# A change to a kernel

A Trainium2 kernel in raw Bass. Each change is traced through the code before it is run; then its result is given, and at the end why.

## The inputs

From the reference program:

~~~python
D_MODEL = 1024
BATCH = 1
SEQ = 256
DEPTH = 1
HEAD_DIM = 64
N_HEADS_MOBA = 8
N_HEADS_RWKV = 8
W_MOBA = N_HEADS_MOBA * HEAD_DIM
W_RWKV = N_HEADS_RWKV * HEAD_DIM
MOBA_BLOCK = 256
MOBA_TOPK = 3
Q_CHUNK = 32
NUM_BUCKETS = 32
MAX_DISTANCE = 1024
D_FF = 2816
DECAY_LORA = 64
AAA_LORA = 64
GATE_LORA = 160
RMS_EPS = 1e-6
GN_EPS = HEAD_DIM * 1e-5
IN_COLS = 3 * W_MOBA + 3 * W_RWKV + 2 * D_MODEL
kernel_name = "hybrid_moba_rwkv7_macaron"
_drawn_inputs = setup_inputs
def setup_inputs(seed: int = 0) -> dict:
    key = jax.random.key(seed)
    ks = iter(jax.random.split(key, 48))
    L, D = DEPTH, D_MODEL
    nrm = lambda shape, s: s * jax.random.normal(next(ks), shape, jnp.float32)
    uni = lambda shape, lo, hi: jax.random.uniform(next(ks), shape, jnp.float32, lo, hi)
    return {
        "x": jax.random.normal(next(ks), (BATCH, SEQ, D), jnp.float32),
        "rel_bias": nrm((NUM_BUCKETS, N_HEADS_MOBA), 0.1),
        "norm_ffn1": 1.0 + nrm((L, D), 0.05),
        "ffn1_gate": _dense(next(ks), (L, D, D_FF), D),
        "ffn1_up": _dense(next(ks), (L, D, D_FF), D),
        "ffn1_down": _dense(next(ks), (L, D_FF, D), D_FF),
        "norm_mix": 1.0 + nrm((L, D), 0.05),
        "w_in": _dense(next(ks), (L, D, IN_COLS), D),
        "mix_rkv": uni((L, 3, W_RWKV), 0.0, 1.0),
        "mix_wag": uni((L, 3, D), 0.0, 1.0),
        "w_lora_a": _dense(next(ks), (L, D, DECAY_LORA), D),
        "w_lora_b": _dense(next(ks), (L, DECAY_LORA, W_RWKV), DECAY_LORA, 0.1),
        "w0": uni((L, W_RWKV), -6.5, -1.5),
        "a_lora_a": _dense(next(ks), (L, D, AAA_LORA), D),
        "a_lora_b": _dense(next(ks), (L, AAA_LORA, W_RWKV), AAA_LORA, 0.1),
        "a0": nrm((L, W_RWKV), 0.1),
        "g_lora_a": _dense(next(ks), (L, D, GATE_LORA), D),
        "g_lora_b": _dense(next(ks), (L, GATE_LORA, W_RWKV), GATE_LORA),
        "k_k": 0.85 + nrm((L, W_RWKV), 0.05),
        "k_a": 1.0 + nrm((L, W_RWKV), 0.05),
        "r_k": nrm((L, N_HEADS_RWKV, HEAD_DIM), 0.1),
        "ln_x_w": 1.0 + nrm((L, W_RWKV), 0.05),
        "ln_x_b": nrm((L, W_RWKV), 0.02),
        "proj_a": _dense(next(ks), (L, W_MOBA, D), W_MOBA),
        "proj_b": _dense(next(ks), (L, W_RWKV, D), W_RWKV),
        "w_out": _dense(next(ks), (L, D, D), D),
        "norm_ffn2": 1.0 + nrm((L, D), 0.05),
        "ffn2_gate": _dense(next(ks), (L, D, D_FF), D),
        "ffn2_up": _dense(next(ks), (L, D, D_FF), D),
        "ffn2_down": _dense(next(ks), (L, D_FF, D), D_FF),
        "norm_final": 1.0 + nrm((D,), 0.05),
    }
def setup_inputs(seed=0):
    import zlib
    import numpy as np
    out = dict(_drawn_inputs(seed))
    spreads = {}
    factors = {'rel_bias': 6.669,
     'w_lora_a': 8.0,
     'w_lora_b': 8.0,
     'a_lora_a': 4.762,
     'a_lora_b': 4.783,
     'a0': 4.563,
     'k_k': 5.559,
     'k_a': 3.994,
     'ln_x_w': 4.118,
     'ln_x_b': 8.0,
     'norm_ffn2': 2.935}
    for name, (base, spread) in spreads.items():
        noise = np.random.default_rng([zlib.crc32(name.encode()), seed]).standard_normal(out[name].shape)
        drawn = base * np.exp(spread * noise) if base else spread * noise
        out[name] = __import__('jax').numpy.asarray(drawn.astype(out[name].dtype))
    for name, factor in factors.items():
        out[name] = (out[name] * factor).astype(out[name].dtype)
    return out
~~~

## The kernel

This version passes the check below. Parts that the changes do not touch are left out, as marked.

~~~python
from contextlib import ExitStack
import concourse.bass as bass
from concourse import mybir
import numpy as np
F32 = mybir.dt.float32
F32R = mybir.dt.float32r
ALU = mybir.AluOpType
ACT = mybir.ActivationFunctionType
P = 128
T = 256
D = 1024
KD = D // P
FF = 2816
FT = FF // P
W = 256
H = 8
HD = 64
WM = H * HD
HT = WM // P
C = 64
NCH = T // C
DL, AL, GL = 64, 64, 160
NB, MAXD = 32, 1024
# ... lines 24 to 30 stand in the diff
N_DOWN1 = N_FFN1 + 2 * FF // W
N_RKV = N_DOWN1 + NDOWN
# ... lines 33 to 35 left out
N_PROJ = N_GATE + 2 * D // W
N_OUT = N_PROJ + D // W
# ... lines 38 to 40 left out
VECS = {}
# ... lines 42 to 44 left out
    VECS[_name] = (sum(c for _, c in VECS.values()), _cols)
NVEC = sum(c for _, c in VECS.values())
# ... lines 47 to 51 left out
C_NEG = C_HOT + 384
C_ALL = C_NEG + 384
def shape_constants():
# ... lines 55 to 76 left out
    bucket = np.where(n < exact, n, np.minimum(large, NB - 1))
    c[:NB, C_HOT:C_HOT + 384] = np.arange(NB)[:, None] == bucket[None, :]
# ... lines 79 to 91 stand in the diff
ab_ready v_ready kc_ready
s_done logits negmax exp_done prob_ready pt_done pt_ready pv_done ya_hi ya_lo
# ... lines 94 to 101 left out
def trunk(nc, A, consts, out):
    bias_dram = nc.dram_tensor("bias_rows", (H, 384), F32, kind="Internal").ap()
    with ExitStack() as ctx:
        def sb(name, shape, dt=F32, scope=ctx):
            return scope.enter_context(nc.sbuf_tensor(name, shape, dt))
        sg = {n: ctx.enter_context(nc.semaphore(n)) for n in SIGNALS}
        w_landed = [ctx.enter_context(nc.semaphore(f"w_landed{i}")) for i in range(2)]
        bank = [ctx.enter_context(nc.psum_tensor(f"bank{i}", [P, 512], F32)) for i in range(8)]
        raw = [sb(f"w_raw{i}", [P, KD, W]) for i in range(2)]
        whi = [sb(f"w_hi{i}", [P, KD, W], F32R) for i in range(2)]
        wlo = [sb(f"w_lo{i}", [P, KD, W], F32R) for i in range(2)]
# ... lines 113 to 131 stand in the diff
            hlo_f = sb("hlo_f", [P, KD, T], F32R, scope=sc)
            silu = sb("silu", [P, 2, T], scope=sc)
            prod = sb("prod", [P, 2, T], scope=sc)
# ... lines 135 to 140 stand in the diff
            r = mb("r", [P, HT, T])
            k = mb("k", [P, HT, T])
# ... lines 143 to 149 left out
            AR = mb("AR", [P, 2, HT, T])
            kt = mb("kt", [P, HT, T])
            gg = mb("gg", [P, HT, T])
            gates = mb("gates", [P, 2 * KD, T])
# ... lines 154 to 158 left out
            xa0, xa1 = gates[:, 0:KD], gates[:, KD:2 * KD]
            diff = AR[:, :, :, :].rearrange("p a j t -> p (a j) t")
# ... lines 161 to 163 left out
            with ExitStack() as sc:
                h_m = mb("h_m", [P, KD, T + 1], scope=sc)
                hhi_m = mb("hhi_m", [P, KD, T], F32R, scope=sc)
                hlo_m = mb("hlo_m", [P, KD, T], F32R, scope=sc)
                rkv = mb("rkv", [P, 3 * HT, T + 1], scope=sc)
# ... lines 169 to 175 left out
                flat = aa[:].rearrange("p j t -> p (j t)")
# ... lines 177 to 179 left out
                flat = gg[:].rearrange("p j t -> p (j t)")
                lgB0, lgB1 = flat[:, 0:WM], flat[0:GL - P, WM:2 * WM]
                qk = mb("qk", [P, 2 * HT, T], scope=sc)
                va = mb("va", [P, 2, WM], scope=sc)
# ... lines 184 to 189 left out
            with ExitStack() as sc:
# ... lines 191 to 193 left out
                NR = mb("NR", [P, H, 2, P], scope=sc)
                KK = mb("KK", [P, H, 2, P], scope=sc)
# ... lines 196 to 200 left out
                AX = mb("AX", [P, 2, H, P], scope=sc)
                AS = IU
            with ExitStack() as sc:
                ybhi = mb("ybhi", [P, HT, T], F32R, scope=sc)
                yblo = mb("yblo", [P, HT, T], F32R, scope=sc)
                pa = mb("pa", [P, 2, T], scope=sc)
# ... lines 207 to 212 stand in the diff
        up_w = [A["ffn1_up"][0].rearrange("(c p) f -> p c f", p=P),
# ... lines 214 to 224 left out
        def _(sp):
            def load(n, half, slot, src, kts=KD, first=0):
# ... lines 227 to 236 stand in the diff
                    load(2 * i + base + 1, None, 1, up_w[f][:, :, bass.ts(i, W)])
                with sp.Fori(0, D // W // 2) as jp:
                    for t in range(6):
                        k0 = sum(KS[:t % 3])
                        load(6 * jp + (down + t), None, t % 2,
                             down_w[f][:, k0:k0 + KS[t % 3], bass.ds(jp * (2 * W) + (t // 3) * W, W)], KS[t % 3])
                if f == 0:
# ... lines 244 to 254 left out
                    with sp.Fori(0, D // W // 2) as i:
                        for s in range(2):
                            cols = bass.ds(i * (2 * W) + s * W, W)
                            sp.wait_ge(sg["lo_ready"], 2 * i + N_PROJ + s - 1)
                            sp.dma_start(raw[s][:, 0:HT], proj_w[0][:, :, cols]).then_inc(w_landed[s], 16)
                            sp.dma_start(raw[s][:, HT:2 * HT], proj_w[1][:, :, cols]).then_inc(w_landed[s], 16)
# ... lines 261 to 285 stand in the diff
            for t, name in ((lwB, "w_lora_b"), (laB, "a_lora_b")):
                pool.dma_start(t, A[name][0]).then_inc(sg["lora_in"], 16)
            pool.dma_start(lgB0, A["g_lora_b"][0][0:P]).then_inc(sg["lora_in"], 16)
            pool.dma_start(lgB1, A["g_lora_b"][0][P:GL]).then_inc(sg["lora_in"], 16)
            nc.gpsimd.memset(one[:], 0.0).then_inc(sg["pads_zero"], 1)
            nc.gpsimd.memset(dec[:, :, 0:1], 0.0).then_inc(sg["pads_zero"], 1)
# ... lines 292 to 298 stand in the diff
                for c in range(KD):
                    nc.gpsimd.tensor_scalar(dst[:, c], diff[:, c], v("mix_wag", which * KD + c), None,
                                            ALU.mult).then_inc(signal, 1)
# ... lines 302 to 313 stand in the diff
                act.wait_ge(w_landed[slot], 16 * half)
                if not isinstance(n, int) or n >= 2:
                    act.wait_ge(sg["multiplied"], n - 1)
# ... lines 317 to 382 stand in the diff
            act.wait_ge(sg["ta_done"], 1)
            nc.scalar.activation(tas[:], bank[3][0:AL, 0:T], ACT.Copy).then_inc(sg["ta_ready"], 1)
# ... lines 385 to 393 left out
            nc.scalar.activation(dec[:, :, 1:C + 1], tmp[:].rearrange("p j (q c) -> p (j q) c", c=C), ACT.Exp,
# ... lines 395 to 406 stand in the diff
                    act.wait_ge(sg["decay_ready"], 1)
                    nc.scalar.activation(tmp[:], kkn[:], ACT.Square).then_inc(sg["kk_sq"], 1)
# ... lines 409 to 412 left out
                if c == 9:
                    act.wait_ge(sg["kk_ss"], 1)
                    for j in range(2):
                        nc.scalar.activation(tmp[:, 2 * j:2 * j + 2],
                                             bank[2 + j][:].rearrange("p (m t) -> p m t", m=2),
                                             ACT.Sqrt).then_inc(sg["kk_norm"], 1)
                if c == 10:
                    act.wait_ge(sg["g_done"], 1)
                    for j in range(2):
# ... lines 422 to 427 stand in the diff
                                     ACT.Copy).then_inc(sg["bias_ready"], 1)
# ... lines 429 to 445 left out
            for q in range(4):
                act.wait_ge(sg["vt_done"], 2 * q + 1)
                arr = (vt, None, bct, kct)[q]
                dst = AX[:, 0, :, 0:HD] if arr is None else arr[:, 0].rearrange("p (h n) -> p h n", n=HD)
# ... lines 450 to 479 left out
            nc.scalar.activation(ybhi[:], kt[:], ACT.Copy).then_inc(sg["yb_hi"], 1)
            for c in range(4):
                act.wait_ge(sg["merged"], c + 1)
# ... lines 483 to 498 stand in the diff
            def link(ins):
                chain[0] += 1
                ins.then_inc(sg["dve_chain"], 1)
                dve.wait_ge(sg["dve_chain"], chain[0])
            def lo(n, slot, kts=KD):
# ... lines 504 to 531 stand in the diff
                                            hid_hi[:, bass.ds(i * 2, 2)].bitcast(F32),
# ... lines 533 to 577 stand in the diff
                link(nc.vector.tensor_tensor(kt[:], src[:, :, 0:T], src[:, :, 1:T + 1], ALU.subtract))
                for j in range(HT):
                    last = nc.vector.scalar_tensor_tensor(out=dst[:, j], in0=kt[:, j], scalar=v("mix_rkv", which * HT + j),
                                                          in1=src[:, j, 1:T + 1], op0=ALU.mult, op1=ALU.add)
# ... lines 582 to 589 stand in the diff
                    shift_mix(1, k, 4)
# ... lines 591 to 682 left out
            for J in range(2):
# ... lines 684 to 722 left out
                for c in range(2):
                    src = bank[6 + c][:].rearrange("p (a j n) -> p a j n", a=2, j=HT)
# ... lines 725 to 753 left out
            dve.wait_ge(sg["g_ready"], 2)
# ... lines 755 to 760 stand in the diff
                link(nc.vector.tensor_tensor(pa[:], gates[:, 2 * c:2 * c + 2], bank2(b), ALU.mult))
                link(nc.vector.tensor_tensor(mg[:, 2 * c:2 * c + 2], gates[:, KD + 2 * c:KD + 2 * c + 2], bank2(b + 1),
                                             ALU.mult))
                nc.vector.tensor_tensor(mg[:, 2 * c:2 * c + 2], mg[:, 2 * c:2 * c + 2], pa[:],
                                        ALU.add).then_inc(sg["merged"], 1)
                dve.wait_ge(sg["m_hi"], c + 1)
                nc.vector.tensor_tensor(mlo[:, 2 * c:2 * c + 2], mg[:, 2 * c:2 * c + 2],
# ... lines 768 to 786 stand in the diff
            def part(dst, lhsT, rhs, start=False):
                return mm(dst, lhsT, rhs, start=start, stop=True, skip_group_check=True)
            def three(dst, slot, k_, cols, xh, xl, start, stop):
# ... lines 790 to 815 stand in the diff
                with pe.Fori(1, NG) as i:
                    chunk(i, 0)
                    chunk(i, 1)
                with pe.Fori(0, D // W // 2) as jp:
                    for t in range(6):
# ... lines 821 to 827 stand in the diff
                            for c in range(KS[part_]):
                                last = three(bank[2 + m][:, 0:T], s, c, slice(m * P, (m + 1) * P),
                                             hid_hi[:, k0 + c], hid_lo[:, k0 + c],
                                             k0 + c == 0, k0 + c == FT - 1)
# ... lines 832 to 840 stand in the diff
                                                   x_tok[:, j, (2 * q + c) * P:(2 * q + c + 1) * P], ident)
# ... lines 842 to 852 stand in the diff
                    pe.wait_ge(sg["mix_taken"], c - 1)
                columns(bank[s], s, hhi_m, hlo_m, q).then_inc(sg["multiplied"], 1)
# ... lines 855 to 862 left out
                return last
# ... lines 864 to 870 stand in the diff
                last = part(bank[6 + j // 2][:, (j % 2) * T:(j % 2 + 1) * T], lwB[:, j * P:(j + 1) * P], tws[:],
# ... lines 872 to 891 left out
            for j in range(HT):
                dst = bank[4 + j // 2][:, (j % 2) * T:(j % 2 + 1) * T]
# ... lines 894 to 1079 left out
            for c in range(4):
                pe.wait_ge(sg["lo_ready"], N_OUT + c + 1)
# ... lines 1082 to 1096 stand in the diff
        "ffn2_down", "norm_final")
def kernel(**inputs):
# ... lines 1099 to 1107 left out
    consts = nc.dram_tensor("in_consts", (P, C_ALL), F32, kind="ExternalInput").ap()
# ... lines 1109 to 1112 left out
~~~

## The check

Each version is built for the chip and then run in the instruction-level simulator with its race detector on. The run must end, and the outputs must be finite and agree with the reference within bounds. A version can fail by a data race, a semaphore race, a deadlock, NaN or inf, wrong values, a read of memory that it has not written, or a refusal by the build. The simulator fills memory that was never written with NaN and refuses most reads of bytes that still belong to an earlier tile.

## Change 1, to the kernel above

~~~diff
--- before.py
+++ after.py
@@ -24,7 +24,7 @@
 RMS_EPS = 1e-6
 GN_EPS = HD * 1e-5
 NEG = -1e30
-KS = (8, 8, 6)
+KS = (7, 7, 8)
 NDOWN = len(KS) * D // W
 EXP_HALF = float(np.exp(-0.5))
 N_FFN1 = 0
@@ -79,13 +79,13 @@
     c[:H, C_NEG:C_NEG + 384] = np.where(dist < 0, NEG, 0.0)[None, :]
     return c
 SIGNALS = """
-x_in vec_in const_in vecT x_T x_loaded vec_ready
+x_in0 x_in1 vec_in ident_in const_in vecT x_T x_loaded vec_ready
 hi_ready lo_ready multiplied
-squares mean_sq rms_ready rstd_ready h_ready hhi_ready hlo_ready
-silu_done hid_prod hid_hi hid_lo down_first x_ffn_even x_ffn_odd
+sq_one sq_sum mean_sq rms_ready rstd_ready gained hhi_ready hlo_ready h_ready
+gate_taken up_taken silu_done hid_prod hid_hi hid_lo down_first x_ffn_even x_ffn_odd
 bias_row bias_row_sb bias_out bias_in bias_flip bias_ready
 lora_in pads_zero h_diff xw_ready xa_ready xg_ready
-mix_taken
+mix_taken gate_sigmoid
 tw_done ta_done tg_done tw_ready ta_ready tg_ready
 z_done a_done g_done sig_w a_ready g_ready decay_ready scan_inputs
 dve_chain kk_sq_in kk_sq kk_ss kk_norm rkk_ready rkk_sum bonus_done
@@ -113,19 +113,17 @@
         x = sb("x", [P, KD, T])
         cst = sb("cst", [P, C_ALL])
         vec = sb("vec", [P, NVEC])
-        rms = sb("rms", [P, T])
-        rstd = sb("rstd", [P, T])
+        sq = sb("sq", [P, 2, T])
+        sqsum = sb("sqsum", [P, 2, T])
+        rstd = sb("rstd", [P, T + 2])
         bias_sb = sb("bias_sb", [H, 384])
         idle = sb("idle", [P, 2])
         def mat(name):
             return cst[:, CCOL[name]:CCOL[name] + P]
         ident, flip = mat("ident"), mat("flip")
+        rstd2 = rstd[:, 0:T].unsqueeze(1).to_broadcast([P, 2, T])
         def v(name, i):
             return vec[:, VECS[name][0] + i:VECS[name][0] + i + 1]
-        with ExitStack() as sc:
-            x_tok = sb("x_tok", [P, 2, D], scope=sc)
-            vec_rows = sb("vec_rows", [NVEC, P], scope=sc)
-            rel = sb("rel", [NB, H], scope=sc)
         with ExitStack() as sc:
             h_f = sb("h_f", [P, KD, T], scope=sc)
             hhi_f = sb("hhi_f", [P, KD, T], F32R, scope=sc)
@@ -135,6 +133,9 @@
             hid_hi = sb("hid_hi_t", [P, FT, T], F32R, scope=sc)
             hid_lo = sb("hid_lo_t", [P, FT, T], F32R, scope=sc)
             out_tok = sb("out_tok", [P, 2, D], scope=sc)
+            x_tok = sb("x_tok", [P, 2, D], scope=sc)
+            vec_rows = sb("vec_rows", [NVEC, P], scope=sc)
+            rel = sb("rel", [NB, H], scope=sc)
         with ExitStack() as mix:
             def mb(name, shape, dt=F32, scope=mix):
                 return sb(name, shape, dt, scope)
@@ -207,6 +208,8 @@
                 mg = mb("mg", [P, KD, T], scope=sc)
                 mhi = mb("mhi", [P, KD, T], F32R, scope=sc)
                 mlo = mb("mlo", [P, KD, T], F32R, scope=sc)
+        h_m1 = h_m[:, :, 1:T + 1]
+        FINAL = ((0, 1), (5, 6))
         yy = r
         gate_w = [A["ffn1_gate"][0].rearrange("(c p) f -> p c f", p=P),
                   A["ffn2_gate"][0].rearrange("(c p) f -> p c f", p=P)]
@@ -227,10 +230,15 @@
                 if not isinstance(n, int) or n >= 2:
                     sp.wait_ge(sg["lo_ready"], n - 1)
                 sp.dma_start(raw[slot][:, first:first + kts], src).then_inc(w_landed[slot], 16)
-            sp.dma_start(x_tok[:], A["x"][0].rearrange("(j p) d -> p j d", p=P)).then_inc(sg["x_in"], 16)
-            sp.dma_start(cst[:], consts).then_inc(sg["const_in"], 16)
+            xs = A["x"][0].rearrange("(j p) d -> p j d", p=P)
+            sp.dma_start(cst[:, 0:P], consts[:, 0:P]).then_inc(sg["ident_in"], 16)
+            for half in range(2):
+                ds = slice(half * D // 2, (half + 1) * D // 2)
+                sp.dma_start(x_tok[:, :, ds], xs[:, :, ds]).then_inc(sg[f"x_in{half}"], 16)
             for f, base, down in FFN:
                 load(base, base // 2, 0, gate_w[f][:, :, 0:W])
+                if f == 0:
+                    sp.dma_start(cst[:, P:C_ALL], consts[:, P:C_ALL]).then_inc(sg["const_in"], 16)
                 load(base + 1, base // 2, 1, up_w[f][:, :, 0:W])
                 with sp.Fori(1, NG) as i:
                     load(2 * i + base, None, 0, gate_w[f][:, :, bass.ts(i, W)])
@@ -261,25 +269,36 @@
                     with sp.Fori(0, D // W // 2) as i:
                         for s in range(2):
                             load(2 * i + N_OUT + s, None, s, w_out[:, :, bass.ds(i * (2 * W) + s * W, W)])
-            sp.wait_ge(sg["final_copied"], 2)
-            sp.wait_ge(sg["final_copied_act"], 2)
-            sp.dma_start(out[0].rearrange("(j p) d -> p j d", p=P), out_tok[:]).then_inc(sg["out_stored"], 16)
-            sp.wait_ge(sg["out_stored"], 16)
+            os = out[0].rearrange("(j p) d -> p j d", p=P)
+            for g in range(2):
+                for j in range(2):
+                    sp.wait_ge((sg["final_copied"], sg["final_copied_act"])[j], g + 1)
+                    ds = slice(g * D // 2, (g + 1) * D // 2)
+                    sp.dma_start(os[:, j, ds], out_tok[:, j, ds]).then_inc(sg["out_stored"], 16)
+            sp.wait_ge(sg["out_stored"], 4 * 16)
         def landings(n):
             return n // 2 + 1 + max(0, min(n // 2, N_OUT // 2 - 1) - N_PROJ // 2 + 1)
         EXTRA2 = landings(N_FFN2) - (N_FFN2 // 2 + 1)
         @block.gpsimd
         def _(pool):
-            row = 0
-            for name, (at, cols) in VECS.items():
-                src = A[name]
-                flat = {1: "d -> d", 2: "l d -> (l d)", 3: "l a d -> (l a d)"}[len(src.shape)]
-                src = (src if len(src.shape) == 1 else src.rearrange(flat)).rearrange("(c p) -> c p", p=P)
-                pool.dma_start(vec_rows[at:at + cols, :], src).then_inc(sg["vec_in"], 16)
-            pool.dma_start(rel[:], A["rel_bias"]).then_inc(sg["vec_in"], 16)
+            def squares(q, signal, first, step):
+                for c in range(4):
+                    pool.wait_ge(signal, first + c * step)
+                    pair = x[:, 2 * c:2 * c + 2]
+                    if c == 0:
+                        if q:
+                            pool.wait_ge(sg["mean_sq"], q)
+                        nc.gpsimd.tensor_tensor(sqsum[:], pair, pair, ALU.mult).then_inc(sg["sq_sum"], 1)
+                    else:
+                        pool.wait_ge(sg["sq_sum"], 4 * q + c)
+                        nc.gpsimd.tensor_tensor(sq[:], pair, pair, ALU.mult).then_inc(sg["sq_one"], 1)
+                        pool.wait_ge(sg["sq_one"], 3 * q + c)
+                        nc.gpsimd.tensor_tensor(sqsum[:], sqsum[:], sq[:], ALU.add).then_inc(sg["sq_sum"], 1)
+            squares(0, sg["x_loaded"], 1, 1)
             pool.wait_ge(sg["bias_row_sb"], 1)
             pool.dma_start(bias_dram, bias_sb[:]).then_inc(sg["bias_out"], 16)
             pool.wait_ge(sg["bias_out"], 16)
+            squares(1, sg["x_ffn_odd"], 2, 1)
             pool.wait_ge(sg["x_ffn_odd"], 1 + KD // 2)
             for t, name in ((lwA, "w_lora_a"), (laA, "a_lora_a"), (lgA[:], "g_lora_a")):
                 pool.dma_start(t, A[name][0].rearrange("(c p) n -> p c n", p=P)).then_inc(sg["lora_in"], 16)
@@ -292,7 +311,7 @@
             nc.gpsimd.memset(rkv[:, :, 0:1], 0.0).then_inc(sg["pads_zero"], 1)
             pool.wait_ge(sg["pads_zero"], 3)
             nc.gpsimd.memset(one[:, :, 0:1], 1.0).then_inc(sg["pads_zero"], 1)
-            pool.wait_ge(sg["h_ready"], 2 * KD)
+            pool.wait_ge(sg["h_ready"], 1)
             nc.gpsimd.tensor_tensor(diff, h_m[:, :, 0:T], h_m[:, :, 1:T + 1], ALU.subtract).then_inc(sg["h_diff"], 1)
             pool.wait_ge(sg["h_diff"], 1)
             def mixed(which, dst, signal):
@@ -302,12 +321,13 @@
                 pool.wait_ge(signal, KD)
                 nc.gpsimd.tensor_tensor(dst, dst, h_m[:, :, 1:T + 1], ALU.add).then_inc(signal, 1)
             mixed(0, xa0, sg["xw_ready"])
-            mixed(1, xa1, sg["xa_ready"])
             pool.wait_ge(sg["tw_done"], 1)
             mixed(2, xa0, sg["xg_ready"])
             pool.wait_ge(sg["multiplied"], N_PROJ)
             pool.wait_ge(sg["xg_ready"], KD + 1)
             pool.dma_start(bias_w[:], bass.AP(bias_dram.tensor, 0, [[1, P], [384, H], [1, T]])).then_inc(sg["bias_in"], 16)
+            squares(2, sg["x_mix"], 1, 1)
+            squares(3, sg["x_ffn_odd"], 2 + KD // 2, 1)
         @block.scalar
         def _(act):
             def hi(n, half, slot, kts=KD):
@@ -317,66 +337,60 @@
                 nc.scalar.activation(whi[slot][:, 0:kts], raw[slot][:, 0:kts], ACT.Copy).then_inc(sg["hi_ready"], 1)
             def hi_at(n, kts=KD):
                 hi(n, landings(n), n % 2, kts)
-            def norm(q, h, hview, split=None):
-                for j in range(4):
-                    nc.scalar.activation(hview[:, 2 * j:2 * j + 2], x[:, 2 * j:2 * j + 2],
-                                         ACT.Square).then_inc(sg["squares"], 1)
+            def rms_root(q, cols=slice(0, T + 2)):
                 act.wait_ge(sg["mean_sq"], q + 1)
-                nc.scalar.activation(rms[:], bank[4][:, 0:T], ACT.Sqrt,
+                nc.scalar.activation(rstd[:, cols], bank[4][:, cols], ACT.Sqrt,
                                      bias=cst[:, C_EPS:C_EPS + 1]).then_inc(sg["rms_ready"], 1)
-                if split is not None:
-                    for j in range(4):
-                        act.wait_ge(sg["h_ready"], q * KD + 2 * j + 2)
-                        nc.scalar.activation(split[:, 2 * j:2 * j + 2], hview[:, 2 * j:2 * j + 2],
-                                             ACT.Copy).then_inc(sg["hhi_ready"], 1)
+            def h_hi(q, j, src, dst):
+                act.wait_ge(sg["gained"], q * KD + 2 * j + 2)
+                nc.scalar.activation(dst[:, 2 * j:2 * j + 2], src[:, 2 * j:2 * j + 2],
+                                     ACT.Copy).then_inc(sg["hhi_ready"], 1)
             def ffn(f, base, down):
                 extra = EXTRA2 if f else 0
                 g0 = NG * f
                 def body(i, nexts):
-                    act.wait_ge(sg["multiplied"], i * 2 + (base + 1))
-                    if not isinstance(i, int) or i + g0 > 0:
-                        act.wait_ge(sg["hid_prod"], i + g0)
-                    nc.scalar.activation(silu[:], bank[0][:], ACT.Silu).then_inc(sg["silu_done"], 1)
+                    act.wait_ge(sg["gate_taken"], i + (g0 + 1))
+                    nc.scalar.activation(silu[:], silu[:], ACT.Silu).then_inc(sg["silu_done"], 1)
                     nexts[0]()
                     nexts[1]()
                     act.wait_ge(sg["hid_prod"], i + (g0 + 1))
                     nc.scalar.activation(hid_hi[:, bass.ds(i * 2, 2)], prod[:], ACT.Copy).then_inc(sg["hid_hi"], 1)
                 def nexts(i):
                     return [lambda s=s: hi(2 * i + (base + 2 + s), i + (base // 2 + 2 + extra), s) for s in range(2)]
+                rms_root(2 * f)
                 body(0, nexts(0))
                 with act.Fori(1, NG - 1) as i:
                     body(i, nexts(i))
                 body(NG - 1, [lambda s=s: hi(down + s, down // 2 + 1 + extra, s) for s in range(2)])
-                def down_pair(jp, steps):
-                    for t in range(2, 2 + steps):
-                        hi(6 * jp + (down + t), 3 * jp + (down // 2 + t // 2 + 1 + extra), t % 2, KS[t % 3])
-                if f == 0:
-                    with act.Fori(0, 2) as jp:
-                        down_pair(jp, 6)
-                else:
-                    down_pair(0, 6)
-                    down_pair(1, 4)
-            act.wait_ge(sg["vecT"], 1)
-            nc.scalar.activation(vec[:], bank[7][:, 0:NVEC], ACT.Copy).then_inc(sg["vec_ready"], 1)
+                for s in range(NDOWN):
+                    if s == NDOWN - 1 and f == 0:
+                        h_hi(1, 3, h_m1, hhi_m)
+                    if s + 2 < NDOWN:
+                        hi(down + s + 2, (down + s + 2) // 2 + 1 + extra, s % 2, KS[(s + 2) % 3])
+                    elif f == 0:
+                        hi(down + s + 2, (down + s + 2) // 2 + 1, s % 2)
+                    if s % 3 == 2 and s < NDOWN - 1 and f == 0:
+                        h_hi(1, s // 3, h_m1, hhi_m)
+            for name, (at, cols) in VECS.items():
+                src = A[name]
+                flat = {1: "d -> d", 2: "l d -> (l d)", 3: "l a d -> (l a d)"}[len(src.shape)]
+                src = (src if len(src.shape) == 1 else src.rearrange(flat)).rearrange("(c p) -> c p", p=P)
+                act.dma_start(vec_rows[at:at + cols, :], src).then_inc(sg["vec_in"], 16)
+            act.dma_start(rel[:], A["rel_bias"]).then_inc(sg["vec_in"], 16)
             for q in range(4):
                 act.wait_ge(sg["x_T"], q + 1)
                 nc.scalar.activation(x[:, 2 * q:2 * q + 2], bank[q][:].rearrange("p (c t) -> p c t", c=2),
                                      ACT.Copy).then_inc(sg["x_loaded"], 1)
-            act.wait_ge(sg["x_loaded"], 4)
-            norm(0, h_f, h_f, hhi_f)
+            act.wait_ge(sg["vecT"], 1)
+            nc.scalar.activation(vec[:], bank[7][:, 0:NVEC], ACT.Copy).then_inc(sg["vec_ready"], 1)
             hi_at(0)
+            for j in range(4):
+                h_hi(0, j, h_f, hhi_f)
             hi_at(1)
             ffn(0, N_FFN1, N_DOWN1)
-            act.wait_ge(sg["x_ffn_odd"], 1 + KD // 2)
-            norm(1, h_m, h_m[:, :, 1:T + 1], hhi_m)
-            def take(c, slot, dst, func=ACT.Copy, scale=1.0):
-                act.wait_ge(sg["multiplied"], N_RKV + c + 1)
-                nc.scalar.activation(dst, bank[slot][:].rearrange("p (m t) -> p m t", m=2), func,
-                                     scale=scale).then_inc(sg["mix_taken"], 1)
             n = N_RKV
-            act.wait_ge(sg["pads_zero"], 4)
+            rms_root(1)
             for c in range(6):
-                take(c, c % 2, rkv[:, 2 * c:2 * c + 2, 1:T + 1])
                 hi_at(n + c + 2)
             act.wait_ge(sg["tw_done"], 1)
             nc.scalar.activation(tws[:], bank[2][0:DL, 0:T], ACT.Tanh).then_inc(sg["tw_ready"], 1)
@@ -395,12 +409,6 @@
                                  scale=-EXP_HALF).then_inc(sg["decay_ready"], 1)
             for c in range(6, 20):
                 n = N_RKV + c
-                if c < 10:
-                    take(c, c % 2, qk[:, 2 * (c - 6):2 * (c - 6) + 2], scale=HD ** -0.5 if c < 8 else 1.0)
-                elif c < 12:
-                    take(c, c % 2, va[:, :, (c - 10) * W:(c - 9) * W])
-                else:
-                    take(c, c % 2, gates[:, 2 * (c - 12):2 * (c - 12) + 2], ACT.Sigmoid)
                 hi_at(n + 2)
                 if c == 7:
                     act.wait_ge(sg["kk_sq_in"], 1)
@@ -422,6 +430,10 @@
                         nc.scalar.activation(gg[:, 2 * j:2 * j + 2],
                                              bank[4 + j][:].rearrange("p (m t) -> p m t", m=2),
                                              ACT.Copy).then_inc(sg["g_ready"], 1)
+                if c >= 12:
+                    act.wait_ge(sg["mix_taken"], c + 1)
+                    gate = gates[:, 2 * (c - 12):2 * (c - 12) + 2]
+                    nc.scalar.activation(gate, gate, ACT.Sigmoid).then_inc(sg["gate_sigmoid"], 1)
             act.wait_ge(sg["bias_flip"], 1)
             for q in range(4):
                 nc.scalar.activation(bias[:, 2 * q:2 * q + 2], bank[2 + q][:].rearrange("p (h t) -> p h t", h=2),
@@ -483,16 +495,18 @@
                 nc.scalar.activation(mhi[:, 2 * c:2 * c + 2], mg[:, 2 * c:2 * c + 2], ACT.Copy).then_inc(sg["m_hi"], 1)
                 hi_at(N_PROJ + c + 2)
             for c in range(4):
+                if c == 3:
+                    h_hi(2, c, h_f, hhi_f)
                 hi_at(N_OUT + c + 2)
-            act.wait_ge(sg["x_mix"], 4)
-            norm(2, h_f, h_f, hhi_f)
+                if c < 3:
+                    h_hi(2, c, h_f, hhi_f)
             ffn(1, N_FFN2, N_DOWN2)
-            act.wait_ge(sg["x_ffn_odd"], 1 + KD)
-            norm(3, h_f, h_f)
-            for q in (1, 3):
-                act.wait_ge(sg["final_T"], q + 1)
-                nc.scalar.activation(out_tok[:, q // 2, (q % 2) * 512:(q % 2 + 1) * 512], bank[q][:],
-                                     ACT.Copy).then_inc(sg["final_copied_act"], 1)
+            rms_root(3, slice(T, T + 2))
+            act.wait_ge(sg["rstd_ready"], 4)
+            act.wait_ge(sg["final_T"], 2)
+            for g in range(2):
+                nc.scalar.activation(out_tok[:, 1, g * 512:(g + 1) * 512], bank[FINAL[g][1]][:], ACT.Identity,
+                                     scale=rstd[:, T + 1:T + 2]).then_inc(sg["final_copied_act"], 1)
         @block.vector
         def _(dve):
             chain = [0]
@@ -504,28 +518,36 @@
                 dve.wait_ge(sg["hi_ready"], n + 1)
                 nc.vector.tensor_tensor(wlo[slot][:, 0:kts], raw[slot][:, 0:kts],
                                         whi[slot][:, 0:kts].bitcast(F32), ALU.subtract).then_inc(sg["lo_ready"], 1)
-            def norm(q, gain, hview, split=None):
+            GAINS = ("norm_ffn1", "norm_mix", "norm_ffn2", "norm_final")
+            def gain(q, j, dst):
+                for m in range(2):
+                    nc.vector.tensor_scalar(dst[:, 2 * j + m], x[:, 2 * j + m], v(GAINS[q], 2 * j + m), None,
+                                            ALU.mult).then_inc(sg["gained"], 1)
+            def h_lo(q, j, src, hh, hl):
+                dve.wait_ge(sg["hhi_ready"], 4 * q + j + 1)
+                nc.vector.tensor_tensor(hl[:, 2 * j:2 * j + 2], src[:, 2 * j:2 * j + 2],
+                                        hh[:, 2 * j:2 * j + 2].bitcast(F32), ALU.subtract).then_inc(sg["hlo_ready"], 1)
+            def inverse_rms(q, cols=slice(0, T + 2)):
                 dve.wait_ge(sg["rms_ready"], q + 1)
-                link(nc.vector.reciprocal(rstd[:], rms[:]))
-                for c in range(KD):
-                    nc.vector.scalar_tensor_tensor(out=hview[:, c], in0=x[:, c], scalar=v(gain, c), in1=rstd[:],
-                                                   op0=ALU.mult, op1=ALU.mult).then_inc(sg["h_ready"], 1)
-                if split is not None:
-                    for j in range(4):
-                        dve.wait_ge(sg["hhi_ready"], 4 * q + j + 1)
-                        nc.vector.tensor_tensor(split[1][:, 2 * j:2 * j + 2], hview[:, 2 * j:2 * j + 2],
-                                                split[0][:, 2 * j:2 * j + 2].bitcast(F32),
-                                                ALU.subtract).then_inc(sg["hlo_ready"], 1)
+                nc.vector.reciprocal(rstd[:, cols], rstd[:, cols]).then_inc(sg["rstd_ready"], 1)
+                dve.wait_ge(sg["rstd_ready"], q + 1)
             def ffn(f, base, down):
                 g0 = NG * f
                 def body(i, nexts):
+                    dve.wait_ge(sg["multiplied"], i * 2 + (base + 1))
+                    if not isinstance(i, int) or i + g0 > 0:
+                        dve.wait_ge(sg["hid_prod"], i + g0)
+                    nc.vector.tensor_tensor(silu[:], bank[0][:].rearrange("p (m t) -> p m t", m=2), rstd2,
+                                            ALU.mult).then_inc(sg["gate_taken"], 1)
                     nexts[0]()
                     dve.wait_ge(sg["multiplied"], i * 2 + (base + 2))
-                    dve.wait_ge(sg["silu_done"], i + (g0 + 1))
                     if not isinstance(i, int) or i + g0 > 0:
                         dve.wait_ge(sg["hid_lo"], i + g0)
-                    nc.vector.tensor_tensor(prod[:], silu[:], bank[1][:].rearrange("p (m t) -> p m t", m=2),
-                                            ALU.mult).then_inc(sg["hid_prod"], 1)
+                    nc.vector.tensor_tensor(prod[:], bank[1][:].rearrange("p (m t) -> p m t", m=2), rstd2,
+                                            ALU.mult).then_inc(sg["up_taken"], 1)
+                    dve.wait_ge(sg["up_taken"], i + (g0 + 1))
+                    dve.wait_ge(sg["silu_done"], i + (g0 + 1))
+                    nc.vector.tensor_tensor(prod[:], silu[:], prod[:], ALU.mult).then_inc(sg["hid_prod"], 1)
                     nexts[1]()
                     dve.wait_ge(sg["hid_hi"], i + (g0 + 1))
                     nc.vector.tensor_tensor(hid_lo[:, bass.ds(i * 2, 2)], prod[:],
@@ -533,45 +555,66 @@
                                             ALU.subtract).then_inc(sg["hid_lo"], 1)
                 def nexts(i):
                     return [lambda s=s: lo(2 * i + (base + 2 + s), s) for s in range(2)]
+                inverse_rms(2 * f)
                 body(0, nexts(0))
                 with dve.Fori(1, NG - 1) as i:
                     body(i, nexts(i))
                 body(NG - 1, [lambda s=s: lo(down + s, s) for s in range(2)])
-                def add_down(jp, half, m):
-                    if m == 0:
-                        dve.wait_ge(sg["down_first"], 2 * jp + (half + f * (D // W) + 1))
-                    else:
-                        dve.wait_ge(sg["multiplied"], 6 * jp + (down + 3 * half + 3))
-                    xt = x[:, bass.ds(4 * jp + (2 * half + m), 1)].rearrange("p a t -> p (a t)")
-                    nc.vector.scalar_tensor_tensor(out=xt, in0=bank[2 + m][:, 0:T], scalar=0.5, in1=xt,
-                                                   op0=ALU.mult, op1=ALU.add)\
-                        .then_inc((sg["x_ffn_even"], sg["x_ffn_odd"])[m], 1)
-                def down_pair(jp, steps):
-                    for t in range(6):
-                        if t < steps:
-                            lo(6 * jp + (down + t + 2), t % 2, KS[(t + 2) % 3])
-                        if t % 3 == 1:
-                            add_down(jp, t // 3, 0)
-                            add_down(jp, t // 3, 1)
-                if f == 0:
-                    with dve.Fori(0, 2) as jp:
-                        down_pair(jp, 6)
-                else:
-                    down_pair(0, 6)
-                    down_pair(1, 4)
+                q, hv = 2 * f + 1, (h_m1, h_f)[f]
+                for s in range(NDOWN):
+                    j = s // 3
+                    if s == NDOWN - 1 and f == 0:
+                        h_lo(q, j, hv, hhi_m, hlo_m)
+                    if s + 2 < NDOWN or f == 0:
+                        lo(down + s + 2, s % 2, KS[(s + 2) % 3] if s + 2 < NDOWN else KD)
+                    if s % 3 == 1:
+                        for m in range(2):
+                            if m == 0:
+                                dve.wait_ge(sg["down_first"], j + f * (D // W) + 1)
+                            else:
+                                dve.wait_ge(sg["multiplied"], down + 3 * j + 3)
+                            nc.vector.scalar_tensor_tensor(out=x[:, 2 * j + m], in0=bank[2 + m][:, 0:T], scalar=0.5,
+                                                           in1=x[:, 2 * j + m], op0=ALU.mult, op1=ALU.add)\
+                                .then_inc((sg["x_ffn_even"], sg["x_ffn_odd"])[m], 1)
+                        for signal in ("x_ffn_even", "x_ffn_odd"):
+                            dve.wait_ge(sg[signal], j + f * (D // W) + 2)
+                        gain(q, j, hv)
+                    if s % 3 == 2 and s < NDOWN - 1 and f == 0:
+                        h_lo(q, j, hv, hhi_m, hlo_m)
             nc.vector.memset(idle[:, 0:1], 0.0).then_inc(sg["x_ffn_even"], 1)
             nc.vector.memset(idle[:, 1:2], 0.0).then_inc(sg["x_ffn_odd"], 1)
+            dve.wait_ge(sg["vec_ready"], 1)
+            for j in range(4):
+                dve.wait_ge(sg["x_loaded"], j + 1)
+                gain(0, j, h_f)
+            lo(0, 0)
+            for j in range(4):
+                h_lo(0, j, h_f, hhi_f, hlo_f)
             dve.wait_ge(sg["bias_row"], 1)
             nc.vector.tensor_tensor(bias_sb[:], bank[6][0:H, 0:384], cst[0:H, C_NEG:C_NEG + 384],
                                     ALU.add).then_inc(sg["bias_row_sb"], 1)
-            dve.wait_ge(sg["vec_ready"], 1)
-            norm(0, "norm_ffn1", h_f, (hhi_f, hlo_f))
-            lo(0, 0)
             lo(1, 1)
             ffn(0, N_FFN1, N_DOWN1)
-            dve.wait_ge(sg["x_ffn_odd"], 1 + KD // 2)
             link(nc.vector.memset(h_m[:, :, 0:1], 0.0))
-            norm(1, "norm_mix", h_m[:, :, 1:T + 1], (hhi_m, hlo_m))
+            inverse_rms(1)
+            dve.wait_ge(sg["hlo_ready"], 8)
+            nc.vector.tensor_tensor(h_m1, h_m1, rstd[:, 0:T].unsqueeze(1).to_broadcast([P, KD, T]),
+                                    ALU.mult).then_inc(sg["h_ready"], 1)
+            def take(c):
+                dve.wait_ge(sg["multiplied"], N_RKV + c + 1)
+                src = bank[c % 2][:].rearrange("p (m t) -> p m t", m=2)
+                if c in (10, 11):
+                    for j in range(2):
+                        last = nc.vector.tensor_scalar(va[:, j, (c - 10) * W:(c - 9) * W], src[:, j],
+                                                       rstd[:, T + j:T + j + 1], None, ALU.mult)
+                elif c in (6, 7):
+                    last = nc.vector.scalar_tensor_tensor(out=qk[:, 2 * (c - 6):2 * (c - 6) + 2], in0=src,
+                                                          scalar=HD ** -0.5, in1=rstd2, op0=ALU.mult, op1=ALU.mult)
+                else:
+                    dst = (rkv[:, 2 * c:2 * c + 2, 1:T + 1] if c < 6 else qk[:, 2 * (c - 6):2 * (c - 6) + 2] if c < 10
+                           else gates[:, 2 * (c - 12):2 * (c - 12) + 2])
+                    last = nc.vector.tensor_tensor(dst, src, rstd2, ALU.mult)
+                last.then_inc(sg["mix_taken"], 1)
             def shift_mix(which, dst, chunk):
                 dve.wait_ge(sg["mix_taken"], chunk)
                 src = rkv[:, which * HT:(which + 1) * HT]
@@ -582,8 +625,16 @@
                 link(last)
             view = lambda t: t[:].rearrange("p j (q c) -> p (j q) c", c=C)
             bank2 = lambda i: bank[i][:].rearrange("p (m t) -> p m t", m=2)
+            dve.wait_ge(sg["pads_zero"], 4)
             for c in range(20):
+                take(c)
                 lo(N_RKV + c + 2, c % 2)
+                if c == 2:
+                    dve.wait_ge(sg["h_diff"], 1)
+                    for i in range(KD):
+                        nc.vector.scalar_tensor_tensor(out=xa1[:, i], in0=diff[:, i], scalar=v("mix_wag", KD + i),
+                                                       in1=h_m1[:, i], op0=ALU.mult,
+                                                       op1=ALU.add).then_inc(sg["xa_ready"], 1)
                 if c == 1:
                     shift_mix(0, r, 2)
                 if c == 3:
@@ -755,6 +806,7 @@
             nc.vector.tensor_tensor(kt[:], yy[:], gg[:], ALU.mult).then_inc(sg["yb_ready"], 1)
             dve.wait_ge(sg["yb_hi"], 1)
             nc.vector.tensor_tensor(yblo[:], kt[:], ybhi[:].bitcast(F32), ALU.subtract).then_inc(sg["yb_lo"], 1)
+            dve.wait_ge(sg["gate_sigmoid"], 8)
             for c in range(4):
                 dve.wait_ge(sg["multiplied"], N_PROJ + c + 1)
                 b = 2 * (c % 2)
@@ -768,19 +820,22 @@
                                         mhi[:, 2 * c:2 * c + 2].bitcast(F32), ALU.subtract).then_inc(sg["m_lo"], 1)
                 lo(N_PROJ + c + 2, c % 2)
             for c in range(4):
-                lo(N_OUT + c + 2, c % 2)
                 dve.wait_ge(sg["multiplied"], N_OUT + c + 1)
                 nc.vector.tensor_tensor(x[:, 2 * c:2 * c + 2], x[:, 2 * c:2 * c + 2], bank2(4 + c % 2),
                                         ALU.add).then_inc(sg["x_mix"], 1)
-            dve.wait_ge(sg["x_mix"], 4)
-            norm(2, "norm_ffn2", h_f, (hhi_f, hlo_f))
+                dve.wait_ge(sg["x_mix"], c + 1)
+                gain(2, c, h_f)
+                if c == 3:
+                    h_lo(2, c, h_f, hhi_f, hlo_f)
+                lo(N_OUT + c + 2, c % 2)
+                if c < 3:
+                    h_lo(2, c, h_f, hhi_f, hlo_f)
             ffn(1, N_FFN2, N_DOWN2)
-            dve.wait_ge(sg["x_ffn_odd"], 1 + KD)
-            norm(3, "norm_final", h_f)
-            for q in (0, 2):
-                dve.wait_ge(sg["final_T"], q + 1)
-                nc.vector.tensor_copy(out_tok[:, q // 2, (q % 2) * 512:(q % 2 + 1) * 512], bank[q][:])\
-                    .then_inc(sg["final_copied"], 1)
+            inverse_rms(3, slice(T, T + 2))
+            dve.wait_ge(sg["final_T"], 2)
+            for g in range(2):
+                nc.vector.tensor_scalar(out_tok[:, 0, g * 512:(g + 1) * 512], bank[FINAL[g][0]][:],
+                                        rstd[:, T:T + 1], None, ALU.mult).then_inc(sg["final_copied"], 1)
         @block.tensor
         def _(pe):
             mm = nc.tensor.matmul
@@ -790,26 +845,32 @@
                 mm(dst, whi[slot][:, k_, cols], xl, start=start, stop=False)
                 mm(dst, wlo[slot][:, k_, cols], xh, start=False, stop=False)
                 return mm(dst, whi[slot][:, k_, cols], xh, start=False, stop=stop)
+            def mean_square(q, cols=True):
+                pe.wait_ge(sg["sq_sum"], 4 * q + 4)
+                if cols:
+                    for a in range(2):
+                        part(bank[4][:, 0:T], mat("mean_d"), sqsum[:, a], a == 0)
+                for j in range(2):
+                    for a in range(2):
+                        last = part(bank[4][:, T + j:T + j + 1], sqsum[:, a, j * P:(j + 1) * P],
+                                    mat("mean_d")[:, 0:1], not cols and a + j == 0)
+                last.then_inc(sg["mean_sq"], 1)
             def columns(dst, slot, hh, hl, q=None, ks=range(KD)):
                 for m in range(2):
+                    if q is not None and m == 1:
+                        mean_square(q)
                     for c in ks:
                         if q is not None and m == 0 and c % 2 == 0:
                             pe.wait_ge(sg["hlo_ready"], 4 * q + c // 2 + 1)
                         last = three(dst[:, m * T:(m + 1) * T], slot, c, slice(m * P, (m + 1) * P),
                                      hh[:, c], hl[:, c], c == ks[0], c == ks[-1])
                 return last
-            def norm(q, hview):
-                for c in range(KD):
-                    if c % 2 == 0:
-                        pe.wait_ge(sg["squares"], 4 * q + c // 2 + 1)
-                    last = mm(bank[4][:, 0:T], mat("mean_d"), hview[:, c], start=c == 0, stop=c == KD - 1)
-                last.then_inc(sg["mean_sq"], 1)
             def ffn(f, base, down, q):
                 g0 = NG * f
                 def chunk(i, s, q_=None):
                     pe.wait_ge(sg["lo_ready"], 2 * i + (base + 1 + s))
                     if not isinstance(i, int) or i + g0 > 0:
-                        pe.wait_ge((sg["silu_done"], sg["hid_prod"])[s], i + g0)
+                        pe.wait_ge((sg["gate_taken"], sg["up_taken"])[s], i + g0)
                     columns(bank[s], s, hhi_f, hlo_f, q_).then_inc(sg["multiplied"], 1)
                 chunk(0, 0, q)
                 chunk(0, 1)
@@ -821,7 +882,7 @@
                         part_, s, half = t % 3, t % 2, t // 3
                         k0 = sum(KS[:part_])
                         pe.wait_ge(sg["lo_ready"], 6 * jp + (down + t + 1))
-                        pe.wait_ge(sg["hid_lo"], g0 + (k0 + KS[part_]) // 2)
+                        pe.wait_ge(sg["hid_lo"], g0 + (k0 + KS[part_] + 1) // 2)
                         for m in range(2):
                             if part_ == 0:
                                 pe.wait_ge((sg["x_ffn_even"], sg["x_ffn_odd"])[m], 2 * jp + (f * (D // W) + half + 1))
@@ -832,9 +893,9 @@
                             if part_ == 2 and m == 0:
                                 last.then_inc(sg["down_first"], 1)
                         last.then_inc(sg["multiplied"], 1)
-            pe.wait_ge(sg["const_in"], 16)
-            pe.wait_ge(sg["x_in"], 16)
+            pe.wait_ge(sg["ident_in"], 16)
             for q in range(4):
+                pe.wait_ge(sg[f"x_in{q // 2}"], 16)
                 for c in range(2):
                     for j in range(2):
                         last = nc.tensor.transpose(bank[q][:, c * T + j * P:c * T + (j + 1) * P],
@@ -842,11 +903,11 @@
                 last.then_inc(sg["x_T"], 1)
             pe.wait_ge(sg["vec_in"], 16 * (len(VECS) + 1))
             nc.tensor.transpose(bank[7][:, 0:NVEC], vec_rows[:], ident[0:NVEC, 0:NVEC]).then_inc(sg["vecT"], 1)
+            pe.wait_ge(sg["const_in"], 16)
             mm(bank[6][0:H, 0:384], rel[:], cst[0:NB, C_HOT:C_HOT + 384], start=True, stop=True)\
                 .then_inc(sg["bias_row"], 1)
-            norm(0, h_f)
+            pe.wait_ge(sg["x_loaded"], 4)
             ffn(0, N_FFN1, N_DOWN1, 0)
-            norm(1, h_m[:, :, 1:T + 1])
             def product(c, s, q=None):
                 pe.wait_ge(sg["lo_ready"], N_RKV + c + 1)
                 if not isinstance(c, int) or c >= 2:
@@ -864,7 +925,7 @@
             pe.wait_ge(sg["lora_in"], 16 * 7)
             pe.wait_ge(sg["xw_ready"], KD + 1)
             lora_in(bank[2][0:DL, 0:T], lwA, xa0, slice(0, DL)).then_inc(sg["tw_done"], 1)
-            pe.wait_ge(sg["xa_ready"], KD + 1)
+            pe.wait_ge(sg["xa_ready"], KD)
             lora_in(bank[3][0:AL, 0:T], laA, xa1, slice(0, AL)).then_inc(sg["ta_done"], 1)
             pe.wait_ge(sg["tw_ready"], 1)
             for j in range(HT):
@@ -1082,15 +1143,16 @@
                 if c >= 2:
                     pe.wait_ge(sg["x_mix"], c - 1)
                 columns(bank[4 + c % 2], c % 2, mhi, mlo).then_inc(sg["multiplied"], 1)
-            norm(2, h_f)
             ffn(1, N_FFN2, N_DOWN2, 2)
-            norm(3, h_f)
-            pe.wait_ge(sg["h_ready"], 4 * KD)
-            for q in range(4):
+            for g in range(2):
                 for i in range(4):
-                    last = nc.tensor.transpose(bank[q][:, i * P:(i + 1) * P],
-                                               h_f[:, 4 * (q % 2) + i, (q // 2) * P:(q // 2 + 1) * P], ident)
+                    c = 4 * g + i
+                    pe.wait_ge(sg["gained"], 3 * KD + c // 2 * 2 + 2)
+                    for j in range(2):
+                        last = nc.tensor.transpose(bank[FINAL[g][j]][:, i * P:(i + 1) * P],
+                                                   h_f[:, c, j * P:(j + 1) * P], ident)
                 last.then_inc(sg["final_T"], 1)
+            mean_square(3, False)
 _INS = ("x", "rel_bias", "norm_ffn1", "ffn1_gate", "ffn1_up", "ffn1_down", "norm_mix", "w_in", "mix_rkv",
         "mix_wag", "w_lora_a", "w_lora_b", "w0", "a_lora_a", "a_lora_b", "a0", "g_lora_a", "g_lora_b", "k_k",
         "k_a", "r_k", "ln_x_w", "ln_x_b", "proj_a", "proj_b", "w_out", "norm_ffn2", "ffn2_gate", "ffn2_up",
~~~

### Trace

1. The diff, in order.
- `KS` becomes (7, 7, 8).
- `SIGNALS` gains `x_in0/1`, `ident_in`, `sq_one`, `sq_sum`, `gained`, `gate_taken`, `up_taken`, `gate_sigmoid`.
- `rms` goes; `sq`, `sqsum` [P,2,T], `rstd` [P,T+2] and the broadcast `rstd2` arrive. `x_tok`, `vec_rows`, `rel` move behind `out_tok`.
- SP: split loads of constants and `x`; four output stores.
- Pool: `squares(q)` on `x`; `mixed(1)` removed; vector loads removed.
- ACT: vector loads, `rms_root`, `h_hi`, in-place Silu, unrolled down loop, no `take`, in-place Sigmoid, scaled final copy.
- DVE: `gain`, `h_lo`, `inverse_rms`, gate/up reads times `rstd2`, unrolled down loop, `take`, `xa1`, reordered out loop.
- PE: `mean_square` on bank 4, new waits, final transposes in banks 0, 1, 5, 6.

2. `KS`. Offsets are 0, 7, 14 and the sum is 22 = FT. PE waits `hid_lo` at g0 + (7+1)//2 = 4, (14+1)//2 = 7, (22+1)//2 = 11. Four chunks give hid rows 0..7, covering 0..6; seven give 0..13; eleven give 0..21. Start is at k 0, stop at k 21. Closed.

3. Start-up. PE needs `ident_in`, then `x_in0` for q 0,1 (columns 0..511) and `x_in1` for q 2,3. `vec_in` still totals `len(VECS) + 1` DMAs and is waited in full. `const_in` precedes `mm(bank[6]...)`, hence `mean_d`, and by `bias_row` or `mean_sq` the ACT and DVE reads of `cst`. That `ident` occupies columns 0..127 rests on an omitted line. SP issues the rest after `load(0)`, which has no `lo_ready` wait. ACT's order is x copies, `vec`, `hi_at(0)`, `h_hi`, `hi_at(1)`; DVE's is gain, `lo(0)`, `h_lo`, bias row, `lo(1)`. Each need is issued earlier on its peer.

4. Pool `squares`. c=0 writes `sqsum` after `mean_sq >= q`, so PE has read the old sums. For c>0, `sq_sum >= 4q+c` guards `sq`, and `sq_one >= 3q+c` guards the add: q=1,c=3 gives 7 and 6, matching three `sq_one` per round. These waits also meet the Trainium skill's GPSIMD warning that consecutive Pool instructions are no barrier.
x signals: q=1 waits `x_ffn_odd` 2..5 (idle memset 1 plus four adds); q=3 waits 6..9. Does odd imply the even half? The even add is earlier on VectorE, a strict FIFO with a per-op pipeline flush; nothing reads it through an unwaited DVE operand, and the odd add's increment comes after. Closed.

5. `mean_square` in PSUM. With `cols`, a=0 into 0:T has start; per the Trainium skill's PSUM page this clears the whole bank's bits on all four quadrants. a=1 adds. Columns T and T+1 are written with start False: a=0 overwrites cleared bits, a=1 adds. With `cols` False only the first matmul starts, and the same holds. The result at T+j is sqsum.T times a column of `mean_d`: mean square with tokens on partitions. Does it break an open group? It sits between the stopped m=0 group and m=1, in bank 4 instead of `dst`. Closed.
Bank 4 before q=2 was read by x_mix 3; PE reaches `mean_square(2)` only after `hlo_ready` 12, later on DVE. The q=3 write follows ACT's q=2 read through `rms_ready` and DVE.

6. FFN body, i=0, f=0. DVE waits `multiplied` 1, writes `silu`, `gate_taken` 1. ACT applies Silu in place, `silu_done` 1, then two `hi`. DVE waits `multiplied` 2, writes `prod`, `up_taken` 1, waits `silu_done` 1, multiplies, `hid_prod` 1. ACT copies, `hid_hi` 1; DVE subtracts, `hid_lo` 1. For i=5, `silu` is rewritten after `hid_prod` 5 and `prod` after `hid_lo` 5, which followed `hid_hi` 5. PE rewrites bank 0 after `gate_taken` i and bank 1 after `up_taken` i. At i=10, f=1 the bases are 11 and match. Does ACT's second `hi` deadlock? It waits `multiplied` 2i+base+2, whose PE chunk needs only older `up_taken` and already issued `lo`. Closed.

7. Down loop, f=0. s=0: `lo(down+2)` with 8 rows, as in `hi`. s=1: `lo(down+3)` with 7, adds at `down_first` 1 and `multiplied` down+3, gains to 10. ACT at s=2 runs `hi(down+4)` and then `h_hi(1,0)` on `gained` 10; DVE then runs `h_lo`. s=10: `lo(down+12)`, adds j=3, `gained` 16. s=11: both engines do the split first, then n=down+13. PE step 11 needs `lo_ready` down+12, supplied by `lo(down+11)` at s=9. No cycle.

8. Do writes to `h_m`, `hhi_m`, `hlo_m` during the down product hit the aliased `hid_hi/hid_lo`? The FFN scope puts h_f at 0..8 KiB, hhi_f and hlo_f to 24, silu/prod to 28, hid to 72, out_tok to 80, x_tok to 88. In mix, r and k take 8, AR 8, kt and gg 8, gates 16: 40 KiB printed, plus twelve omitted lines holding at least kkn, aa, tmp, dec and one. Whether those reach 32 KiB is in left-out lines; nothing printed shows an overlap. Overlap with `x_tok` or `vec_rows` is harmless: their PE readers finished before `vec_ready` and `x_loaded`.
Conversely, `h_f/hhi_f/hlo_f` written in the out loop cover mix's first 24 KiB. `yy` was last read by DVE before `yb_ready`/`yb_hi`. PE reads `mhi/mlo`, which lie in the last mix scope. The common part grows about 3 KiB; the total cannot be formed.

9. Mix. PE multiplies unscaled `h*gain`; `take` scales by `rstd`. `rms_root(1)` waits `mean_sq` 2, which follows `hlo_ready` 8, so the FFN reads of `rstd` are done. `h_m1` is scaled after `hlo_ready` 8, when ACT's reads are over too. `va[:, j]` uses `rstd[:, T+j]`, tokens on partitions: right. `qk` 6,7 carry 0.125. One PSUM tensor per DVE instruction, all outputs in SBUF or fp32: legal.
`pads_zero` 4 is waited before `take`. `xa1` needs `h_diff`; Pool gives it after `h_ready`. PE waits KD, matching eight increments. The `product(0, ..., 1)` call is left out; only one call with q can fit the counts.

10. Gates alias xa0/xa1. `take(12)` follows `lo(N_RKV+13)`, whose `hi` follows ACT's `g_done` wait at c=10; so the LoRA reads are finished. ACT sigmoids after `mix_taken` c+1; DVE merges after `gate_sigmoid` 8.

11. Out loop. c=0: `multiplied` N_OUT+1, x add, `gained` 18, `lo(N_OUT+2)`, `h_lo`. PE c=1 uses `lo(N_OUT+1)` from the proj loop; c=2 uses this one. c=3 splits first on both engines. `rms_root(2)` overwrites `rstd` after all takes. Closed.

12. End. `gained` 24+2..24+8 precedes each transpose; banks 0, 1 were last read by earlier DVE ops, banks 5, 6 long before. `rstd_ready` reaches 4. Bank 0/5 with T and bank 1/6 with T+1 give the right halves; stores wait 1 and 2 on each counter, and 64 is the total.

13. The printed lines show no fault. The riskiest access is the early write to `h_m/hhi_m` while PE reads `hid_*`; its layout is partly unseen, though the sum makes separation likely. The early `h_f` write is closed by `yb_hi`, and bank 4's shared bits by the single start. The forecast is a pass, with reserve for layout and space.

Verdict before the run: it passes the check (chance of passing: 83 in 100).

### Result

The version passed the check.

## Why change 1 passed

A near version failed with a data race:

~~~text
RaceCondition: Single-core race (core 0)
WRITE(hhi_f) without proper synchronization with prior op READ(rel) which is PE instruction #18, but this WRITE is only synchronized with PE instructions through #17.
Prior Instruction I-1877 :  PE Matmult wait:S[const_in]>=16 out=[dt.float32@bank6_set:[[512, 8], [1, 384]]] in=[dt.float32@cst_set+1730:[[2498, 32], [1, 384]], dt.float32@rel_set:[[8, 32], [1, 8]]] start_tensor_calc=True stop_tensor_calc=True tile_size=(32, 32) tile_position=(0, 0)  update:S[bias_row]++1
[cut]
~~~

From that version to this one:

~~~diff
--- before.py
+++ after.py
@@ -126,8 +126,4 @@
             return vec[:, VECS[name][0] + i:VECS[name][0] + i + 1]
         with ExitStack() as sc:
-            x_tok = sb("x_tok", [P, 2, D], scope=sc)
-            vec_rows = sb("vec_rows", [NVEC, P], scope=sc)
-            rel = sb("rel", [NB, H], scope=sc)
-        with ExitStack() as sc:
             h_f = sb("h_f", [P, KD, T], scope=sc)
             hhi_f = sb("hhi_f", [P, KD, T], F32R, scope=sc)
@@ -138,4 +134,7 @@
             hid_lo = sb("hid_lo_t", [P, FT, T], F32R, scope=sc)
             out_tok = sb("out_tok", [P, 2, D], scope=sc)
+            x_tok = sb("x_tok", [P, 2, D], scope=sc)
+            vec_rows = sb("vec_rows", [NVEC, P], scope=sc)
+            rel = sb("rel", [NB, H], scope=sc)
         with ExitStack() as mix:
             def mb(name, shape, dt=F32, scope=mix):
~~~

The weak place is start-up storage. Below 8 KiB of the scope, `x_tok` (8192 bytes) would match `h_f`. `vec_rows` (512 bytes) and `rel` (32 bytes) would then lie in `hhi_f`.

The near version allocated those three in a closed scope before `h_f`. The message names WRITE(hhi_f) against READ(rel) by PE #18, with the write ordered only through #17. The writer is likely `h_hi(0, j, h_f, hhi_f)`. It waits for `gained`; the gain follows `vec_ready`, which follows the `vecT` transpose. The `rel` matmul comes after that transpose and also waits for `const_in`, and nothing on the path waits for `bias_row`. The rule, from the message, is that a write over reused bytes must be synchronized with the earlier read.

Here `rel = sb("rel", [NB, H], scope=sc)` follows `out_tok` in the same scope, so the three share no bytes with `h_f` or `hhi_f`. Later mix buffers may overlap them, but DVE passes `dve.wait_ge(sg["bias_row"], 1)` before `ffn(0, ...)`.

The starting kernel had the overlap too. There DVE waited for `bias_row` before `norm(0, "norm_ffn1", h_f, (hhi_f, hlo_f))`, and ACT split only after `h_ready`. The change moves gain and split ahead of that wait, so the separate storage, or another wait that covers the read of `rel`, is needed.

The trace in hindsight. The forecast was right, but no step closed the deciding risk. Step 3 traced the new start-up order without asking who still reads `rel`. Step 8 placed `x_tok` at 80 to 88 KiB, yet cleared only "Overlap with `x_tok` or `vec_rows`" and left out `rel`, the one the near run caught. Step 13 named `h_m/hhi_m` against `hid_*` as riskiest; the pass settles that overlap and the space doubt for the simulator.

Step 4 leans on VectorE's pipeline flush, which the Trainium skill says is no visibility fence; the simulator reported no race there, and a chip was not run. Steps 3, 8 and 9 rested partly on left-out lines, the last by guessing the `product` call.

To carry over. When a change lets a split or gain run before a wait it used to follow, list every buffer whose bytes the destination reuses, the smallest included, and find the wait that covers each one's last reader or the allocation that separates them.
